# A change to a kernel

A Trainium2 kernel in Tile. Each change is traced through the code before it is run; then its result is given, and at the end why.

## The inputs

From the reference program:

~~~python
D_MODEL = 2048
BATCH = 1
SEQ = 256
DEPTH = 2
HEAD_DIM = 128
ROPE_THETA = 10000.0
LN_EPS = 1e-5
Q_BLOCK = 128
NSA_HEADS = D_MODEL // (2 * HEAD_DIM)
NSA_KV_HEADS = 2
CMP_BLOCK = 32
CMP_STRIDE = 16
SEL_BLOCK = 64
N_SELECT = 16
NSA_WINDOW = 512
NSA_Q_BLOCK = 64
SWA_HEADS = D_MODEL // (2 * HEAD_DIM)
SWA_KV_HEADS = 2
SWA_WINDOW = 128
DIL_HEADS = D_MODEL // HEAD_DIM
DIL_PATTERNS = ((128, 1), (512, 4), (2048, 16))
D_FF = 4 * D_MODEL
DN_ALPHA = (2 * DEPTH) ** 0.25
DN_BETA = (8 * DEPTH) ** -0.25
N_EVEN = (DEPTH + 1) // 2
N_ODD = DEPTH // 2
NSA_Q = NSA_HEADS * HEAD_DIM
NSA_KV = NSA_KV_HEADS * HEAD_DIM
SWA_Q = SWA_HEADS * HEAD_DIM
SWA_KV = SWA_KV_HEADS * HEAD_DIM
EVEN_WIDTHS = (NSA_Q, 3 * NSA_KV, 3 * NSA_KV, 3 * NSA_HEADS, SWA_Q, SWA_KV, SWA_KV)
EVEN_IN = sum(EVEN_WIDTHS)
EVEN_OUT = NSA_Q + SWA_Q
DIL_QKV = 3 * DIL_HEADS * HEAD_DIM
ODD_IN = len(DIL_PATTERNS) * DIL_QKV
ODD_OUT = DIL_HEADS * HEAD_DIM
~~~

The reference program's inputs, by name, type and shape:

~~~text
x: float32 [1, 256, 2048]
positions: int32 [1, 256]
e_w_in: float32 [1, 2048, 4120]
e_w_o: float32 [1, 2048, 2048]
nsa_pe_k: float32 [1, 32, 128]
nsa_pe_v: float32 [1, 32, 128]
nsa_ck_w1: float32 [1, 4096, 128]
nsa_ck_w2: float32 [1, 128, 128]
nsa_cv_w1: float32 [1, 4096, 128]
nsa_cv_w2: float32 [1, 128, 128]
swa_sinks: float32 [1, 8]
o_w_in: float32 [1, 2048, 18432]
o_w_o: float32 [1, 2048, 2048]
ln1_g: float32 [2, 2048]
ln1_b: float32 [2, 2048]
mlp_w1: float32 [2, 2048, 8192]
mlp_w2: float32 [2, 8192, 2048]
ln2_g: float32 [2, 2048]
ln2_b: float32 [2, 2048]
~~~

## The kernel

This version passes the check below.

~~~python
import math
from collections import deque
from contextlib import ExitStack
from fractions import Fraction
import numpy as np
import concourse.bass as bass
import concourse.tile as tile
from concourse import mybir
from concourse._compat import with_exitstack
F32 = mybir.dt.float32
F32R = mybir.dt.float32r
I32 = mybir.dt.int32
AF = mybir.ActivationFunctionType
OP = mybir.AluOpType
AX = mybir.AxisListType
D, T, DH, FF = 2048, 256, 128, 8192
ALPHA = 4.0 ** 0.25
SCALE = DH ** -0.5
EPS = 1e-5
NEG = -1e38
BIG = 3e38
MAGIC = 12582912.0
CM_A = 0
CM_B = 384
CM_C = 640
CM_V = 672
CM_0 = 674
CM_1 = CM_0 + 512
CM_2 = CM_1 + 128
CM_I = CM_2 + 128
CM_F = CM_I + 128
CM_S = CM_F + 1
CM_N = CM_S + 1
RAW_BUFS = 6
W_BUFS = 3
def shape_constants():
    c = np.zeros((128, CM_N), np.float32)
    q = np.arange(128)[:, None]
    neg = np.float32(NEG)
    def mask(ok):
        return np.where(ok, np.float32(0), neg)
    k1, k2 = np.arange(128)[None, :], np.arange(256)[None, :]
    c[:, CM_A:CM_A + 128] = mask(k1 <= q)
    c[:, CM_A + 128:CM_A + 384] = mask(k2 <= q + 128)
    c[:, CM_B:CM_B + 256] = mask((k2 <= q + 128) & (q + 128 - k2 < 128))
    n = np.arange(16)[None, :]
    for t in range(2):
        c[:, CM_C + 16 * t:CM_C + 16 * t + 16] = mask((16 * n + 31 <= q + 128 * t) & (n < 15))
        c[:, CM_V + t] = (q[:, 0] + 128 * t >= 31)
    pos = np.arange(256)
    tt = 4 * (pos % 64) + pos // 64
    for t in range(2):
        tq = tt[128 * t:128 * t + 128][:, None]
        c[:, CM_0 + 256 * t:CM_0 + 256 * t + 256] = mask((tt[None, :] <= tq) & (tq - tt[None, :] < 129))
    tq, tk = tt[:128][:, None], tt[None, :128]
    c[:, CM_1:CM_1 + 128] = mask((tq % 4 == tk % 4) & (tk <= tq))
    c[:, CM_2:CM_2 + 128] = mask((tq % 16 == tk % 16) & (tk <= tq))
    c[:, CM_I:CM_I + 128] = np.eye(128)
    inv = (10000.0 ** (-np.arange(0, 128, 2) / 128)).astype(np.float32)
    c[:, CM_F] = np.concatenate([inv, inv])
    c[:, CM_S] = np.where(np.arange(128) < 64, 2 * np.pi, -2 * np.pi)
    return c
def turn_pieces(n):
    pi = Fraction(31415926535897932384626433832795028841971693993751058209749445923078164, 10 ** 70)
    rest, out = 1 / (2 * pi), []
    for _ in range(n):
        m, e = math.frexp(float(rest))
        p = math.ldexp(round(math.ldexp(m, 12)), e - 12)
        out.append(p)
        rest -= Fraction(p)
    return out
@with_exitstack
def tile_hybrid_trunk(ctx: ExitStack, tc: tile.TileContext, x, positions, e_w_in, e_w_o, nsa_pe_k, nsa_pe_v,
                      nsa_ck_w1, nsa_ck_w2, nsa_cv_w1, nsa_cv_w2, swa_sinks, o_w_in, o_w_o,
                      ln1_g, ln1_b, mlp_w1, mlp_w2, ln2_g, ln2_b, consts, out):
    nc = tc.nc
    pe, act, dve, pool = nc.tensor, nc.scalar, nc.vector, nc.gpsimd
    cp = ctx.enter_context(tc.tile_pool(name="cp", bufs=1))
    big = ctx.enter_context(tc.tile_pool(name="big", bufs=1))
    wp = ctx.enter_context(tc.tile_pool(name="wp", bufs=W_BUFS))
    ap = ctx.enter_context(tc.tile_pool(name="ap", bufs=2))
    ps = ctx.enter_context(tc.tile_pool(name="ps", bufs=6, space=bass.MemoryType.PSUM))
    pm = ctx.enter_context(tc.tile_pool(name="pm", bufs=2, space=bass.MemoryType.PSUM))
    cst = cp.tile([128, CM_N], F32, name="cst")
    nc.scalar.dma_start(cst, consts)
    ident = cst[:, CM_I:CM_I + 128]
    later = deque()
    def tick(n):
        while n > 0 and later:
            try:
                next(later[0])
                n -= 1
            except StopIteration:
                later.popleft()
    def drain():
        while later:
            tick(1)
    def bank(name):
        return pm.tile([128, 512], F32, name=name, tag="m")
    def hi_lo(hi, lo, src):
        act.copy(hi, src)
        dve.tensor_tensor(lo, src, hi.bitcast(F32), op=OP.subtract)
    def pair():
        return big.tile([128, 16, 2, T], F32R, name="xc")
    def hpair():
        return big.tile([128, 16, 2, T], F32R, name="hc")
    def transposed(xc, src, c, t, n=4):
        tp = bank("tp").rearrange("p (j q) -> p j q", j=4)
        for j in range(n):
            pe.transpose(tp[:, j], src[:, (c + j) * 128:(c + j + 1) * 128], ident)
        ts = slice(t * 128, t * 128 + 128)
        hi_lo(xc[:, c:c + n, 0, ts], xc[:, c:c + n, 1, ts], tp[:, :n])
    def w_chunks(w, row0, segs, order=range(16), before=None, ticks=1):
        n = sum(b for _, b in segs)
        ck = 4 if n <= 256 else 2
        order = list(order)
        for i in range(0, 16, ck):
            if before is not None:
                before(order[i:i + ck])
            r0 = row0 + order[i] * 128
            raw = wp.tile([128, ck, n], F32, name="raw", bufs=RAW_BUFS)
            o = 0
            for c0, b in segs:
                nc.sync.dma_start(raw[:, :, o:o + b], w[r0:r0 + ck * 128, c0:c0 + b]
                                  .rearrange("(a p) n -> p a n", p=128))
                o += b
            wh = wp.tile([128, ck, n], F32R, name="wh")
            wl = wp.tile([128, ck, n], F32R, name="wl")
            hi_lo(wh, wl, raw)
            for k in range(ck):
                yield order[i + k], i + k == 0, i + k == 15, wh[:, k], wl[:, k]
            tick(ticks)
    def gemm_tok(xc, w, row0, segs, **kw):
        n = sum(b for _, b in segs)
        acc = [ps.tile([128, 512], F32, name="acc")[:, :n] for _ in range(2)]
        for kt, first, last, wh, wl in w_chunks(w, row0, segs, **kw):
            for t in range(2):
                a, b = xc[:, kt, 0, t * 128:(t + 1) * 128], xc[:, kt, 1, t * 128:(t + 1) * 128]
                pe.matmul(acc[t], lhsT=a, rhs=wh, start=first, stop=False)
                pe.matmul(acc[t], lhsT=a, rhs=wl, start=False, stop=False)
                pe.matmul(acc[t], lhsT=b, rhs=wh, start=False, stop=last)
        return acc
    def gemm_feat(xc, w, row0, col0, n, **kw):
        acc = [ps.tile([128, 512], F32, name="acc") for _ in range(n // 128)]
        for kt, first, last, wh, wl in w_chunks(w, row0, [(col0, n)], **kw):
            for f in range(n // 128):
                fs = slice(f * 128, (f + 1) * 128)
                if not last:
                    pe.matmul(acc[f], lhsT=wh[:, fs], rhs=xc[:, kt], start=first, stop=False)
                pe.matmul(acc[f][:, 0:T], lhsT=wl[:, fs], rhs=xc[:, kt, 0], start=False, stop=False)
                if last:
                    pe.matmul(acc[f], lhsT=wh[:, fs], rhs=xc[:, kt], start=False, stop=True)
        return acc
    def join(dst, acc):
        act.copy(dst, acc[:, T:2 * T])
        dve.tensor_tensor(dst, acc[:, 0:T], dst, op=OP.add)
    xnat = big.tile([128, 2, D], F32, name="xnat", tag="hc")
    for c in range(4):
        for t in range(2):
            nc.sync.dma_start(xnat[:, t, c * 512:(c + 1) * 512], x[0, t * 128:(t + 1) * 128, c * 512:(c + 1) * 512])
    xr = big.tile([128, 2, D], F32, name="xr")
    xp = x[0].rearrange("(v b) c -> b v c", b=4)
    sk = cp.tile([128, 8], F32, name="sk")
    nsk = cp.tile([128, 8], F32, name="nsk")
    half = cp.tile([128, 1], F32, name="half")
    neghalf = cp.tile([128, 1], F32, name="neghalf")
    cosT = cp.tile([128, 2, T], F32, name="cosT")
    sinT = cp.tile([128, 2, T], F32, name="sinT")
    def side_loads():
        pool.dma_start(sk, swa_sinks.to_broadcast([128, 8]))
        for b in range(4):
            pool.dma_start(xr[(b % 2) * 64:(b % 2) * 64 + 64, b // 2, :], xp[b])
        dve.memset(half, math.pi / 2)
        dve.memset(neghalf, -0.5)
        dve.tensor_scalar(nsk, sk, -1.0, None, op0=OP.mult)
        yield
    def tables():
        posi = big.tile([128, T], I32, name="posi", tag="sgb")
        pool.dma_start(posi, positions.to_broadcast([128, T]))
        t2 = lambda nm, dt=F32: ap.tile([128, T], dt, name=nm, tag="t2", bufs=T_BUFS)
        ang, al, ah, tot = t2("ang"), t2("al"), t2("ah", F32R), t2("tot")
        dve.tensor_copy(ang, posi)
        dve.tensor_scalar(ang, ang, cst[:, CM_F:CM_F + 1], None, op0=OP.mult)
        dve.tensor_copy(ah, ang)
        dve.tensor_tensor(al, ang, ah.bitcast(F32), op=OP.subtract)
        yield
        c = turn_pieces(5)
        terms = [(ah.bitcast(F32), v) for v in c] + [(al, v) for v in c[:4]]
        terms.sort(key=lambda z: abs(z[1]))
        for i, (a, v) in enumerate(terms):
            it = big.tile([128, T], I32, name="it", tag="sgb")
            dve.tensor_scalar(it, a, v, None, op0=OP.mult)
            fr = ang if i else tot
            dve.scalar_tensor_tensor(fr, a, v, it, op0=OP.mult, op1=OP.subtract)
            if i:
                dve.tensor_tensor(tot, tot, fr, op=OP.add)
            yield
        f, fa = al, ah.bitcast(F32)
        dve.tensor_scalar(ang, tot, MAGIC, MAGIC, op0=OP.add, op1=OP.subtract)
        dve.tensor_tensor(f, tot, ang, op=OP.subtract)
        dve.tensor_scalar(f, f, 0.4999999, -0.4999999, op0=OP.min, op1=OP.max)
        fa = t2("fa")
        dve.scalar_tensor_tensor(fa, f, -1.0, f, op0=OP.mult, op1=OP.max)
        act.activation(sinT[:, 0], f, AF.Sin, scale=cst[:, CM_S:CM_S + 1])
        act.activation(cosT[:, 0], fa, AF.Sin, bias=half, scale=-2 * math.pi)
        yield
        for z in (sinT, cosT):
            dve.tensor_copy(z[:, 1].rearrange("p (b v) -> p b v", b=4), z[:, 0].rearrange("p (v b) -> p b v", b=4))
        yield
    def rope(dst, perm):
        h = dst.shape[1]
        A = ap.tile([128, h, T], F32, name="ropeA", tag="t2", bufs=T_BUFS)
        B = ap.tile([128, h, T], F32, name="ropeB", tag="t2", bufs=T_BUFS)
        dve.tensor_tensor(A, dst, cosT[:, perm][:, None].to_broadcast([128, h, T]), op=OP.mult)
        for o, i in ((0, 64), (64, 0)):
            dve.tensor_tensor(B[o:o + 64], dst[i:i + 64], sinT[i:i + 64, perm][:, None].to_broadcast([64, h, T]),
                              op=OP.mult)
            if i:
                yield
        dve.tensor_tensor(dst, A, B, op=OP.add)
        yield
    def qk(n=4):
        return ap.tile([128, n, T], F32, name="qk", bufs=4)
    def vv(n=512):
        return ap.tile([128, 2, n], F32, name="vv", bufs=3)
    def feat(xc, w, col0, n, roped, perm, **kw):
        dst = qk(n // 128)
        acc = gemm_feat(xc, w, 0, col0, n, **kw)
        for f in range(n // 128):
            join(dst[:, f], acc[f])
        for f in roped:
            later.append(rope(dst[:, f:f + 2], perm))
        return dst
    def softmax_exp(s, negm, l):
        act.activation(s, s, AF.Exp, bias=negm, scale=-1.0, accum_out=l)
    def masked(dst, src, mask, init, negm):
        dve.tensor_tensor_reduce(dst, src, mask, -SCALE, init, OP.add, OP.min, negm)
    def put_o(oc, h, po, perm):
        d = (oc[:, h, 0], oc[:, h, 1])
        if perm:
            d = [z.rearrange("p (b v) -> p b v", b=4) for z in d]
            po = po.rearrange("p (v b) -> p b v", b=4)
        hi_lo(d[0], d[1], po)
    def slab():
        return big.tile([128, 8, 512], F32, name="slab", tag="sgb")
    def probs_T():
        return ap.tile([128, 4, 128], F32, name="pT", bufs=3)
    e_in = e_w_in[0]
    xc = pair()
    def first(kts):
        for t in range(2):
            transposed(xc, xnat[:, t], kts[0], t, len(kts))
    later.append(side_loads())
    later.append(tables())
    acc = gemm_tok(xc, e_in, 0, [(2048, 256), (3864, 256)], before=first)
    vS, bv = vv(256), vv(256)
    for t in range(2):
        act.copy(vS[:, t], acc[t][:, 0:256])
        act.copy(bv[:, t], acc[t][:, 256:512])
    vW = vv(256)
    gate = cp.tile([128, 2, 24], F32, name="gate")
    acc = gemm_tok(xc, e_in, 0, [(2304, 280)])
    for t in range(2):
        act.copy(vW[:, t], acc[t][:, 0:256])
        dve.tensor_scalar(gate[:, t], acc[t][:, 256:280], -80.0, None, op0=OP.max)
    def gates():
        act.activation(gate, gate, AF.Exp, scale=-1.0)
        dve.tensor_scalar(gate, gate, 1.0, None, op0=OP.add)
        dve.reciprocal(gate, gate)
        yield
    gq = gate.rearrange("p q (h b) -> p b h q", b=3)
    drain()
    kcT = cp.tile([128, 2, 16], F32, name="kcT")
    pool.memset(kcT, 0.0)
    vc = cp.tile([16, 2, 128], F32, name="vc")
    pool.memset(vc, 0.0)
    def compress(src, pe_in, w1, w2, finish):
        pen = ap.tile([32, 128], F32, name="pen", bufs=1)
        pool.dma_start(pen, pe_in)
        w2s = ap.tile([128, 128], F32, name="w2s", bufs=1)
        pool.dma_start(w2s, w2)
        tp = bank("tp")
        pe.transpose(tp[:, 0:32], pen, cst[0:32, CM_I:CM_I + 32])
        peT = ap.tile([128, 32], F32, name="peT", bufs=1)
        act.copy(peT, tp[:, 0:32])
        ph = bank("ph")
        yield
        blk = big.tile([128, 2, 16, 2, 15], F32, name="blk", tag="sgb")
        for a in range(2):
            for g in range(2):
                dve.tensor_tensor(blk[:, a, :, g], src[:, g, 16 * a:16 * a + 240].rearrange("p (n s) -> p s n", s=16),
                                  peT[:, 16 * a:16 * a + 16][:, :, None].to_broadcast([128, 16, 15]), op=OP.add)
            for j in range(16):
                if j % 8 == 0:
                    wr = wp.tile([128, 8, 128], F32, name="wr", tag="raw", bufs=RAW_BUFS)
                    r0 = (a * 16 + j) * 128
                    nc.sync.dma_start(wr, w1[r0:r0 + 1024].rearrange("(j d) o -> d j o", d=128))
                pe.matmul(ph[:, 0:30], lhsT=wr[:, j % 8], rhs=blk[:, a, j], start=a == 0 and j == 0,
                          stop=a == 1 and j == 15)
                if j % 8 == 7:
                    yield
        u = ap.tile([128, 30], F32, name="u")
        v = ap.tile([128, 30], F32, name="v")
        h = ap.tile([128, 30], F32, name="h")
        act.copy(h, ph[:, 0:30])
        dve.tensor_tensor(u, h, h, op=OP.mult)
        dve.tensor_tensor(u, u, h, op=OP.mult)
        dve.scalar_tensor_tensor(u, u, 0.044715, h, op0=OP.mult, op1=OP.add)
        act.activation(v, u, AF.Tanh, scale=math.sqrt(2.0 / math.pi))
        dve.tensor_scalar(v, v, 1.0, 0.5, op0=OP.add, op1=OP.mult)
        dve.tensor_tensor(h, v, h, op=OP.mult)
        yield
        finish(h, w2s)
        yield
    def finish_k(h, w2s):
        pk = bank("pk")
        pe.matmul(pk[:, 0:30], lhsT=w2s, rhs=h, start=True, stop=True)
        act.copy(kcT[:, :, 0:15], pk[:, 0:30].rearrange("p (g n) -> p g n", g=2))
    def finish_v(h, w2s):
        pv = bank("pv")
        for g in range(2):
            pe.matmul(pv[0:15, g * 128:(g + 1) * 128], lhsT=h[:, g * 15:(g + 1) * 15], rhs=w2s, start=True, stop=True)
        act.copy(vc[0:15], pv[0:15, 0:256].rearrange("p (g n) -> p g n", g=2))
    def swa(qT, g):
        nm = ap.tile([128, 8], F32, name="nm")
        l = ap.tile([128, 8], F32, name="l")
        S = slab()
        for h in range(4):
            sc = bank("sc")
            pe.matmul(sc[:, 0:128], lhsT=qT[:, h, 0:128], rhs=bkT[:, g, 0:128], start=True, stop=True)
            pe.matmul(sc[:, 128:384], lhsT=qT[:, h, 128:256], rhs=bkT[:, g, 0:256], start=True, stop=True)
            s = S[:, h]
            hs = nsk[:, 4 * g + h:4 * g + h + 1]
            for t, cs, cm in ((0, slice(0, 128), CM_A), (1, slice(128, 384), CM_B)):
                i = 2 * h + t
                masked(s[:, cs], sc[:, cs], cst[:, cm:cm + 128 * (t + 1)], hs, nm[:, i:i + 1])
                softmax_exp(s[:, cs], nm[:, i:i + 1], l[:, i:i + 1])
            yield
        e = ap.tile([128, 8], F32, name="e")
        dve.tensor_tensor(e.rearrange("p (h q) -> p h q", q=2), nm.rearrange("p (h q) -> p h q", q=2),
                          sk[:, 4 * g:4 * g + 4][:, :, None].to_broadcast([128, 4, 2]), op=OP.add)
        act.activation(e, e, AF.Exp)
        dve.tensor_tensor(l, l, e, op=OP.add)
        r = ap.tile([128, 8], F32, name="r")
        dve.reciprocal(r, l)
        for h in range(4):
            s = S[:, h]
            dve.tensor_scalar(s[:, 0:128], s[:, 0:128], r[:, 2 * h:2 * h + 1], None, op0=OP.mult)
            dve.tensor_scalar(s[:, 128:384], s[:, 128:384], r[:, 2 * h + 1:2 * h + 2], None, op0=OP.mult)
            tp = bank("tp").rearrange("p (j q) -> p j q", j=4)
            for j in range(3):
                pe.transpose(tp[:, j], s[:, j * 128:(j + 1) * 128], ident)
            pT = probs_T()
            act.copy(pT[:, 0:3], tp[:, 0:3])
            yield
            po = bank("po")
            pe.matmul(po[:, 0:256], lhsT=bv[:, 0, g * 128:(g + 1) * 128], rhs=pT[:, 0:2], start=True, stop=False)
            pe.matmul(po[:, 128:256], lhsT=bv[:, 1, g * 128:(g + 1) * 128], rhs=pT[:, 2], start=False, stop=True)
            put_o(oc, 8 + 4 * g + h, po[:, 0:256], True)
            yield
    def nsa(qT, g):
        gs = slice(4 * g, 4 * g + 4)
        scc = bank("scc")
        for h in range(4):
            for t in range(2):
                i = 2 * h + t
                pe.matmul(scc[:, i * 16:(i + 1) * 16], lhsT=qT[:, h, t * 128:(t + 1) * 128], rhs=kcT[:, g],
                          start=True, stop=True)
        c = ap.tile([128, 8, 16], F32, name="c")
        dve.tensor_tensor(c.rearrange("p (h q) n -> p h q n", q=2),
                          scc[:, 0:128].rearrange("p (h q n) -> p h q n", q=2, n=16),
                          cst[:, CM_C:CM_C + 32].rearrange("p (q n) -> p q n", q=2)[:, None].to_broadcast([128, 4, 2, 16]),
                          op=OP.add)
        cm = ap.tile([128, 8], F32, name="cm")
        dve.tensor_reduce(cm, c, axis=AX.X, op=OP.max)
        dve.tensor_tensor(c, c, cm[:, :, None].to_broadcast([128, 8, 16]), op=OP.subtract)
        act.activation(c, c, AF.Exp, scale=SCALE)
        yield
        cl = ap.tile([128, 8], F32, name="cl")
        dve.tensor_reduce(cl, c, axis=AX.X, op=OP.add)
        dve.reciprocal(cl, cl)
        cl2 = cl.rearrange("p (h q) -> p h q", q=2)
        dve.tensor_tensor(cl2, cl2, gq[:, 0, gs], op=OP.mult)
        dve.tensor_tensor(cl2, cl2, cst[:, CM_V:CM_V + 2][:, None].to_broadcast([128, 4, 2]), op=OP.mult)
        dve.tensor_tensor(c, c, cl[:, :, None].to_broadcast([128, 8, 16]), op=OP.mult)
        yield
        S = slab()
        L = ap.tile([128, 4, 2, 2], F32, name="nl")
        nm = ap.tile([128, 4, 2, 2], F32, name="nnm")
        for h in range(4):
            for t in range(2):
                n = 128 * (t + 1)
                sc = bank("sc")
                s = S[:, 2 * h + t]
                q = qT[:, h, t * 128:(t + 1) * 128]
                for b, k in ((0, kA[:, 2 + g]), (1, kW[:, g])):
                    pe.matmul(sc[:, b * n:(b + 1) * n], lhsT=q, rhs=k[:, :n], start=True, stop=True)
                m = cst[:, CM_A + 128 * t:CM_A + 128 * t + n]
                for b in range(2):
                    bs = slice(b * n, (b + 1) * n)
                    masked(s[:, bs], sc[:, bs], m, BIG, nm[:, h, b, t:t + 1])
                    softmax_exp(s[:, bs], nm[:, h, b, t:t + 1], L[:, h, b, t:t + 1])
                yield
        dve.reciprocal(L, L)
        for h in range(4):
            l = L[:, h]
            dve.tensor_tensor(l, l, gq[:, 1:3, 4 * g + h], op=OP.mult)
            pTa, pTb = probs_T(), probs_T()
            tpa = bank("tpa").rearrange("p (j q) -> p j q", j=4)
            tpb = bank("tpb").rearrange("p (j q) -> p j q", j=4)
            for t in range(2):
                n = 128 * (t + 1)
                s = S[:, 2 * h + t]
                for b in range(2):
                    dve.tensor_scalar(s[:, b * n:(b + 1) * n], s[:, b * n:(b + 1) * n], l[:, b, t:t + 1], None,
                                      op0=OP.mult)
                    pe.transpose(tpa[:, 2 * b + t], s[:, b * n:b * n + 128], ident)
                    if t:
                        pe.transpose(tpb[:, b], s[:, b * n + 128:b * n + 256], ident)
                pe.transpose(tpb[0:16, 2 + t], c[:, 2 * h + t], ident)
            act.copy(pTa, tpa)
            act.copy(pTb[:, 0:2], tpb[:, 0:2])
            act.copy(pTb[0:16, 2:4], tpb[0:16, 2:4])
            yield
            po = bank("po")
            gw = slice(g * 128, (g + 1) * 128)
            pe.matmul(po[:, 0:256], lhsT=vS[:, 0, gw], rhs=pTa[:, 0:2], start=True, stop=False)
            pe.matmul(po[:, 0:256], lhsT=vW[:, 0, gw], rhs=pTa[:, 2:4], start=False, stop=False)
            pe.matmul(po[:, 0:256], lhsT=vc[:, g], rhs=pTb[0:16, 2:4], start=False, stop=False)
            pe.matmul(po[:, 128:256], lhsT=vS[:, 1, gw], rhs=pTb[:, 0], start=False, stop=False)
            pe.matmul(po[:, 128:256], lhsT=vW[:, 1, gw], rhs=pTb[:, 1], start=False, stop=True)
            put_o(oc, 4 * g + h, po[:, 0:256], True)
            yield
    kv = feat(xc, e_in, 1536, 512, (0,), 0)
    kW, vcT = kv[:, 0:2], kv[:, 2:4]
    later.append(compress(vcT, nsa_pe_v[0], nsa_cv_w1[0], nsa_cv_w2[0], finish_v))
    kA = feat(xc, e_in, 1024, 512, (0, 2), 0)
    later.append(compress(kA, nsa_pe_k[0], nsa_ck_w1[0], nsa_ck_w2[0], finish_k))
    later.append(gates())
    bkT = feat(xc, e_in, 3608, 256, (0,), 0, ticks=2)
    oc = hpair()
    for g in range(2):
        later.append(swa(feat(xc, e_in, 2584 + 512 * g, 512, (0, 2), 0, ticks=2), g))
    for g in range(2):
        later.append(nsa(feat(xc, e_in, 512 * g, 512, (0, 2), 0, ticks=3), g))
    st = [cp.tile([128, 4, 6], F32, name=f"st{t}") for t in range(2)]
    def add_to(acc, nb, fac, stats):
        for t in range(2):
            z = xr[:, t, nb * 512:(nb + 1) * 512]
            dve.scalar_tensor_tensor(z, z, fac, acc[t], op0=OP.mult, op1=OP.add)
            if stats:
                dve.bn_stats(st[t][:, nb], z)
    def load_gb(g_in, b_in, i):
        gb = big.tile([128, 2, D], F32, name="gb", tag="sgb")
        pool.dma_start(gb[:, 0], g_in[i:i + 1].to_broadcast([128, D]))
        pool.dma_start(gb[:, 1], b_in[i:i + 1].to_broadcast([128, D]))
        return gb
    def layer_norm(gb, each):
        mv = [ap.tile([128, 2], F32, name=f"mv{t}") for t in range(2)]
        rs = [ap.tile([128, 1], F32, name=f"rs{t}") for t in range(2)]
        for t in range(2):
            dve.bn_aggr(mv[t], st[t])
            dve.tensor_scalar(mv[t][:, 1:2], mv[t][:, 1:2], EPS, None, op0=OP.add)
            pool.tensor_tensor(rs[t], mv[t][:, 1:2], neghalf, op=OP.pow)
        for c in range(4):
            cs = slice(c * 512, (c + 1) * 512)
            for t in range(2):
                z = xr[:, t, cs]
                dve.scalar_tensor_tensor(z, z, mv[t][:, 0:1], gb[:, 0, cs], op0=OP.subtract, op1=OP.mult)
                dve.scalar_tensor_tensor(z, z, rs[t], gb[:, 1, cs], op0=OP.mult, op1=OP.add)
                each(c, t)
    def project(w, order, done, gin, bin_, i):
        def before(kts):
            if kts[0] in done:
                drain()
        gb = None
        for nb in range(4):
            acc = gemm_tok(oc, w, 0, [(nb * 512, 512)], order=order, before=before, ticks=4)
            if gb is None:
                gb = load_gb(gin, bin_, i)
            add_to(acc, nb, ALPHA, True)
        xc = pair()
        layer_norm(gb, lambda c, t: transposed(xc, xr[:, t], 4 * c, t))
        return xc
    def mlp(xc, w1, w2):
        for f in range(4):
            hc = hpair()
            def square(z, k):
                dve.scalar_tensor_tensor(z, z, 0.0, z, op0=OP.max, op1=OP.mult)
                hi_lo(hc[:, k:k + 2, 0], hc[:, k:k + 2, 1], z)
                yield
            for nb in range(4):
                acc = gemm_feat(xc, w1, 0, f * 2048 + nb * 512, 512)
                for i in range(2):
                    z = ap.tile([128, 2, T], F32, name="z", tag="t2", bufs=T_BUFS)
                    for j in range(2):
                        join(z[:, j], acc[2 * i + j])
                    later.append(square(z, 4 * nb + 2 * i))
            for nb in range(4):
                acc = gemm_tok(hc, w2, f * 2048, [(nb * 512, 512)],
                               before=lambda kts: drain() if kts[0] >= 12 else None)
                add_to(acc, nb, ALPHA if f == 0 else 1.0, f == 3)
    xc = project(e_w_o[0], list(range(8, 16)) + list(range(8)), (4,), ln1_g, ln1_b, 0)
    gb = load_gb(ln2_g, ln2_b, 0)
    mlp(xc, mlp_w1[0], mlp_w2[0])
    xc = pair()
    layer_norm(gb, lambda c, t: transposed(xc, xr[:, t], 4 * c, t))
    o_in = o_w_in[0]
    oc = hpair()
    def dilated_scores(qT, kT, g, s, nm):
        for h in range(4):
            sc = bank("sc")
            n = 256 if g == 0 else 128
            o = (0, 256, 384)[g]
            for t in range(2):
                i = 2 * h + t
                ks = slice(0, 256) if g == 0 else slice(t * 128, t * 128 + 128)
                pe.matmul(sc[:, t * n:(t + 1) * n], lhsT=qT[:, h, t * 128:(t + 1) * 128], rhs=kT[:, h, ks],
                          start=True, stop=True)
                mo = (CM_0 + 256 * t, CM_1, CM_2)[g]
                masked(s[:, i, o:o + n], sc[:, t * n:(t + 1) * n], cst[:, mo:mo + n],
                       BIG if g == 0 else nm[:, g - 1, i:i + 1], nm[:, g, i:i + 1])
            yield
    def dilated_exp(s, nm, r):
        l = ap.tile([128, 8], F32, name="l")
        for i in range(8):
            softmax_exp(s[:, i], nm[:, 2, i:i + 1], l[:, i:i + 1])
            if i % 2:
                yield
        dve.reciprocal(r, l)
    def dilated_out(s, r, V, hb):
        for h in range(4):
            pTa = ap.tile([128, 2, 2, 128], F32, name="pT", bufs=3)
            pTb = ap.tile([128, 2, 2, 128], F32, name="pT", bufs=3)
            for t in range(2):
                i = 2 * h + t
                dve.tensor_scalar(s[:, i], s[:, i], r[:, i:i + 1], None, op0=OP.mult)
                tp = bank("tp").rearrange("p (j q) -> p j q", j=4)
                for j in range(4):
                    pe.transpose(tp[:, j], s[:, i, j * 128:(j + 1) * 128], ident)
                act.copy(pTa[:, :, t], tp[:, 0:2])
                act.copy(pTb[:, :, t], tp[:, 2:4])
            yield
            po = bank("po")
            hc = slice(h * 128, (h + 1) * 128)
            pe.matmul(po[:, 0:256], lhsT=V[0][:, 0, hc], rhs=pTa[:, 0], start=True, stop=False)
            pe.matmul(po[:, 0:256], lhsT=V[0][:, 1, hc], rhs=pTa[:, 1], start=False, stop=False)
            for t in range(2):
                for g in (1, 2):
                    pe.matmul(po[:, t * 128:(t + 1) * 128], lhsT=V[g][:, t, hc], rhs=pTb[:, g - 1, t],
                              start=False, stop=t == 1 and g == 2)
            put_o(oc, 4 * hb + h, po[:, 0:256], False)
            yield
    for hb in range(4):
        s = None
        for g in range(3):
            col = g * 6144 + hb * 512
            qT = feat(xc, o_in, col, 512, (0, 2), 1, ticks=2)
            kT = feat(xc, o_in, col + 2048, 512, (0, 2), 1, ticks=2)
            if s is None:
                drain()
                s = slab()
                nm = ap.tile([128, 3, 8], F32, name="nm3")
                r = ap.tile([128, 8], F32, name="r")
            later.append(dilated_scores(qT, kT, g, s, nm))
        later.append(dilated_exp(s, nm, r))
        V = []
        for g in range(3):
            acc = gemm_tok(xc, o_in, 0, [(g * 6144 + 4096 + hb * 512, 512)], ticks=2)
            v = vv()
            V.append(v)
            for t in range(2):
                act.copy(v[:, t], acc[t])
        later.append(dilated_out(s, r, V, hb))
    xc = project(o_w_o[0], list(range(16)), (12,), ln1_g, ln1_b, 1)
    gb = load_gb(ln2_g, ln2_b, 1)
    mlp(xc, mlp_w1[1], mlp_w2[1])
    ov = out[0].rearrange("(v b) c -> b v c", b=4)
    def store(c, t):
        cs = slice(c * 512, (c + 1) * 512)
        for u in range(2):
            nc.sync.dma_start(ov[2 * t + u][:, cs], xr[u * 64:(u + 1) * 64, t, cs])
    layer_norm(gb, store)
T_BUFS = 6
_INS = ['x', 'positions', 'e_w_in', 'e_w_o', 'nsa_pe_k', 'nsa_pe_v', 'nsa_ck_w1', 'nsa_ck_w2', 'nsa_cv_w1',
        'nsa_cv_w2', 'swa_sinks', 'o_w_in', 'o_w_o', 'ln1_g', 'ln1_b', 'mlp_w1', 'mlp_w2', 'ln2_g', 'ln2_b']
def kernel(**inputs):
    import concourse.bacc as _bacc
    from concourse.bass_utils import run_bass_kernel_spmd as _run
    nc = _bacc.Bacc("TRN2", target_bir_lowering=False, num_devices=1)
    arrays, args = {}, []
    given = [(n, np.ascontiguousarray(inputs[n])) for n in _INS] + [("consts", shape_constants())]
    for name, a in given:
        arrays[f"in_{name}_dram"] = a
        args.append(nc.dram_tensor(f"in_{name}_dram", a.shape, mybir.dt.from_np(a.dtype), kind="ExternalInput").ap())
    args.append(nc.dram_tensor("out_0_dram", (1, T, D), F32, kind="ExternalOutput").ap())
    with tile.TileContext(nc) as tc:
        tile_hybrid_trunk(tc, *args)
    r = _run(nc, [arrays], core_ids=[0])
    return r.results[0]["out_0_dram"]
~~~

## The check

Each version is built for the chip and then run in the instruction-level simulator with its race detector on. The run must end, and the outputs must be finite and agree with the reference within bounds. A version can fail by a data race, a semaphore race, a deadlock, NaN or inf, wrong values, a read of memory that it has not written, or a refusal by the build. The simulator fills memory that was never written with NaN and refuses most reads of bytes that still belong to an earlier tile. Tile gives a tile its slot at its first write; tiles of one tag take their slots in the order in which the code first writes them, while other ready work may be reordered; a deadlock over slots is found when the kernel is built.

## Change 1, to the kernel above

~~~diff
--- before.py
+++ after.py
@@ -20,17 +20,18 @@
 NEG = -1e38
 BIG = 3e38
 MAGIC = 12582912.0
-CM_A = 0
-CM_B = 384
-CM_C = 640
-CM_V = 672
-CM_0 = 674
+CM_I = 0
+CM_F = 128
+CM_S = 129
+CM_H = 130
+CM_A = 130
+CM_B = CM_A + 384
+CM_C = CM_B + 256
+CM_V = CM_C + 32
+CM_0 = CM_V + 2
 CM_1 = CM_0 + 512
 CM_2 = CM_1 + 128
-CM_I = CM_2 + 128
-CM_F = CM_I + 128
-CM_S = CM_F + 1
-CM_N = CM_S + 1
+CM_N = CM_2 + 128
 RAW_BUFS = 6
 W_BUFS = 3
 def shape_constants():
@@ -82,7 +83,7 @@
     ps = ctx.enter_context(tc.tile_pool(name="ps", bufs=6, space=bass.MemoryType.PSUM))
     pm = ctx.enter_context(tc.tile_pool(name="pm", bufs=2, space=bass.MemoryType.PSUM))
     cst = cp.tile([128, CM_N], F32, name="cst")
-    nc.scalar.dma_start(cst, consts)
+    nc.scalar.dma_start(cst[:, :CM_H], consts[:, :CM_H])
     ident = cst[:, CM_I:CM_I + 128]
     later = deque()
     def tick(n):
@@ -155,7 +156,7 @@
         act.copy(dst, acc[:, T:2 * T])
         dve.tensor_tensor(dst, acc[:, 0:T], dst, op=OP.add)
     xnat = big.tile([128, 2, D], F32, name="xnat", tag="hc")
-    for c in range(4):
+    def load_x(c):
         for t in range(2):
             nc.sync.dma_start(xnat[:, t, c * 512:(c + 1) * 512], x[0, t * 128:(t + 1) * 128, c * 512:(c + 1) * 512])
     xr = big.tile([128, 2, D], F32, name="xr")
@@ -167,16 +168,18 @@
     cosT = cp.tile([128, 2, T], F32, name="cosT")
     sinT = cp.tile([128, 2, T], F32, name="sinT")
     def side_loads():
-        pool.dma_start(sk, swa_sinks.to_broadcast([128, 8]))
+        nc.sync.dma_start(cst[:, CM_H:], consts[:, CM_H:])
+        nc.sync.dma_start(sk, swa_sinks.to_broadcast([128, 8]))
+        dve.tensor_scalar(nsk, sk, -1.0, None, op0=OP.mult)
+        yield
         for b in range(4):
-            pool.dma_start(xr[(b % 2) * 64:(b % 2) * 64 + 64, b // 2, :], xp[b])
+            nc.sync.dma_start(xr[(b % 2) * 64:(b % 2) * 64 + 64, b // 2, :], xp[b])
+            yield
+    def tables():
+        posi = big.tile([128, T], I32, name="posi", tag="sgb")
         dve.memset(half, math.pi / 2)
         dve.memset(neghalf, -0.5)
-        dve.tensor_scalar(nsk, sk, -1.0, None, op0=OP.mult)
-        yield
-    def tables():
-        posi = big.tile([128, T], I32, name="posi", tag="sgb")
-        pool.dma_start(posi, positions.to_broadcast([128, T]))
+        nc.scalar.dma_start(posi, positions.to_broadcast([128, T]))
         t2 = lambda nm, dt=F32: ap.tile([128, T], dt, name=nm, tag="t2", bufs=T_BUFS)
         ang, al, ah, tot = t2("ang"), t2("al"), t2("ah", F32R), t2("tot")
         dve.tensor_copy(ang, posi)
@@ -244,14 +247,17 @@
     def slab():
         return big.tile([128, 8, 512], F32, name="slab", tag="sgb")
     def probs_T():
-        return ap.tile([128, 4, 128], F32, name="pT", bufs=3)
+        return ap.tile([128, 4, 128], F32, name="pT", bufs=P_BUFS)
     e_in = e_w_in[0]
     xc = pair()
+    load_x(0)
     def first(kts):
         for t in range(2):
             transposed(xc, xnat[:, t], kts[0], t, len(kts))
+        if kts[0] % 4 == 2 and kts[0] < 14:
+            load_x(kts[0] // 4 + 1)
+    later.append(tables())
     later.append(side_loads())
-    later.append(tables())
     acc = gemm_tok(xc, e_in, 0, [(2048, 256), (3864, 256)], before=first)
     vS, bv = vv(256), vv(256)
     for t in range(2):
@@ -269,7 +275,6 @@
         dve.reciprocal(gate, gate)
         yield
     gq = gate.rearrange("p q (h b) -> p b h q", b=3)
-    drain()
     kcT = cp.tile([128, 2, 16], F32, name="kcT")
     pool.memset(kcT, 0.0)
     vc = cp.tile([16, 2, 128], F32, name="vc")
@@ -343,20 +348,27 @@
         dve.tensor_tensor(l, l, e, op=OP.add)
         r = ap.tile([128, 8], F32, name="r")
         dve.reciprocal(r, l)
-        for h in range(4):
+        P = {}
+        def probs(h):
             s = S[:, h]
             dve.tensor_scalar(s[:, 0:128], s[:, 0:128], r[:, 2 * h:2 * h + 1], None, op0=OP.mult)
             dve.tensor_scalar(s[:, 128:384], s[:, 128:384], r[:, 2 * h + 1:2 * h + 2], None, op0=OP.mult)
             tp = bank("tp").rearrange("p (j q) -> p j q", j=4)
             for j in range(3):
                 pe.transpose(tp[:, j], s[:, j * 128:(j + 1) * 128], ident)
-            pT = probs_T()
+            pT = P[h] = probs_T()
             act.copy(pT[:, 0:3], tp[:, 0:3])
-            yield
+        def values(h):
+            pT = P.pop(h)
             po = bank("po")
             pe.matmul(po[:, 0:256], lhsT=bv[:, 0, g * 128:(g + 1) * 128], rhs=pT[:, 0:2], start=True, stop=False)
             pe.matmul(po[:, 128:256], lhsT=bv[:, 1, g * 128:(g + 1) * 128], rhs=pT[:, 2], start=False, stop=True)
             put_o(oc, 8 + 4 * g + h, po[:, 0:256], True)
+        for h in range(5):
+            if h < 4:
+                probs(h)
+            if h:
+                values(h - 1)
             yield
     def nsa(qT, g):
         gs = slice(4 * g, 4 * g + 4)
@@ -402,10 +414,11 @@
                     softmax_exp(s[:, bs], nm[:, h, b, t:t + 1], L[:, h, b, t:t + 1])
                 yield
         dve.reciprocal(L, L)
-        for h in range(4):
+        P = {}
+        def probs(h):
             l = L[:, h]
             dve.tensor_tensor(l, l, gq[:, 1:3, 4 * g + h], op=OP.mult)
-            pTa, pTb = probs_T(), probs_T()
+            pTa, pTb = P[h] = probs_T(), probs_T()
             tpa = bank("tpa").rearrange("p (j q) -> p j q", j=4)
             tpb = bank("tpb").rearrange("p (j q) -> p j q", j=4)
             for t in range(2):
@@ -421,7 +434,8 @@
             act.copy(pTa, tpa)
             act.copy(pTb[:, 0:2], tpb[:, 0:2])
             act.copy(pTb[0:16, 2:4], tpb[0:16, 2:4])
-            yield
+        def values(h):
+            pTa, pTb = P.pop(h)
             po = bank("po")
             gw = slice(g * 128, (g + 1) * 128)
             pe.matmul(po[:, 0:256], lhsT=vS[:, 0, gw], rhs=pTa[:, 0:2], start=True, stop=False)
@@ -430,6 +444,11 @@
             pe.matmul(po[:, 128:256], lhsT=vS[:, 1, gw], rhs=pTb[:, 0], start=False, stop=False)
             pe.matmul(po[:, 128:256], lhsT=vW[:, 1, gw], rhs=pTb[:, 1], start=False, stop=True)
             put_o(oc, 4 * g + h, po[:, 0:256], True)
+        for h in range(5):
+            if h < 4:
+                probs(h)
+            if h:
+                values(h - 1)
             yield
     kv = feat(xc, e_in, 1536, 512, (0,), 0)
     kW, vcT = kv[:, 0:2], kv[:, 2:4]
@@ -437,12 +456,12 @@
     kA = feat(xc, e_in, 1024, 512, (0, 2), 0)
     later.append(compress(kA, nsa_pe_k[0], nsa_ck_w1[0], nsa_ck_w2[0], finish_k))
     later.append(gates())
-    bkT = feat(xc, e_in, 3608, 256, (0,), 0, ticks=2)
+    bkT = feat(xc, e_in, 3608, 256, (0,), 0)
     oc = hpair()
     for g in range(2):
-        later.append(swa(feat(xc, e_in, 2584 + 512 * g, 512, (0, 2), 0, ticks=2), g))
+        later.append(swa(feat(xc, e_in, 2584 + 512 * g, 512, (0, 2), 0), g))
     for g in range(2):
-        later.append(nsa(feat(xc, e_in, 512 * g, 512, (0, 2), 0, ticks=3), g))
+        later.append(nsa(feat(xc, e_in, 512 * g, 512, (0, 2), 0), g))
     st = [cp.tile([128, 4, 6], F32, name=f"st{t}") for t in range(2)]
     def add_to(acc, nb, fac, stats):
         for t in range(2):
@@ -452,8 +471,8 @@
                 dve.bn_stats(st[t][:, nb], z)
     def load_gb(g_in, b_in, i):
         gb = big.tile([128, 2, D], F32, name="gb", tag="sgb")
-        pool.dma_start(gb[:, 0], g_in[i:i + 1].to_broadcast([128, D]))
-        pool.dma_start(gb[:, 1], b_in[i:i + 1].to_broadcast([128, D]))
+        nc.sync.dma_start(gb[:, 0], g_in[i:i + 1].to_broadcast([128, D]))
+        nc.sync.dma_start(gb[:, 1], b_in[i:i + 1].to_broadcast([128, D]))
         return gb
     def layer_norm(gb, each):
         mv = [ap.tile([128, 2], F32, name=f"mv{t}") for t in range(2)]
@@ -529,9 +548,11 @@
                 yield
         dve.reciprocal(r, l)
     def dilated_out(s, r, V, hb):
-        for h in range(4):
-            pTa = ap.tile([128, 2, 2, 128], F32, name="pT", bufs=3)
-            pTb = ap.tile([128, 2, 2, 128], F32, name="pT", bufs=3)
+        P = {}
+        def probs(h):
+            pTa = ap.tile([128, 2, 2, 128], F32, name="pT", bufs=P_BUFS)
+            pTb = ap.tile([128, 2, 2, 128], F32, name="pT", bufs=P_BUFS)
+            P[h] = pTa, pTb
             for t in range(2):
                 i = 2 * h + t
                 dve.tensor_scalar(s[:, i], s[:, i], r[:, i:i + 1], None, op0=OP.mult)
@@ -540,7 +561,8 @@
                     pe.transpose(tp[:, j], s[:, i, j * 128:(j + 1) * 128], ident)
                 act.copy(pTa[:, :, t], tp[:, 0:2])
                 act.copy(pTb[:, :, t], tp[:, 2:4])
-            yield
+        def values(h):
+            pTa, pTb = P.pop(h)
             po = bank("po")
             hc = slice(h * 128, (h + 1) * 128)
             pe.matmul(po[:, 0:256], lhsT=V[0][:, 0, hc], rhs=pTa[:, 0], start=True, stop=False)
@@ -550,13 +572,18 @@
                     pe.matmul(po[:, t * 128:(t + 1) * 128], lhsT=V[g][:, t, hc], rhs=pTb[:, g - 1, t],
                               start=False, stop=t == 1 and g == 2)
             put_o(oc, 4 * hb + h, po[:, 0:256], False)
+        for h in range(5):
+            if h < 4:
+                probs(h)
+            if h:
+                values(h - 1)
             yield
     for hb in range(4):
         s = None
         for g in range(3):
             col = g * 6144 + hb * 512
-            qT = feat(xc, o_in, col, 512, (0, 2), 1, ticks=2)
-            kT = feat(xc, o_in, col + 2048, 512, (0, 2), 1, ticks=2)
+            qT = feat(xc, o_in, col, 512, (0, 2), 1)
+            kT = feat(xc, o_in, col + 2048, 512, (0, 2), 1)
             if s is None:
                 drain()
                 s = slab()
@@ -566,7 +593,7 @@
         later.append(dilated_exp(s, nm, r))
         V = []
         for g in range(3):
-            acc = gemm_tok(xc, o_in, 0, [(g * 6144 + 4096 + hb * 512, 512)], ticks=2)
+            acc = gemm_tok(xc, o_in, 0, [(g * 6144 + 4096 + hb * 512, 512)])
             v = vv()
             V.append(v)
             for t in range(2):
@@ -582,6 +609,7 @@
             nc.sync.dma_start(ov[2 * t + u][:, cs], xr[u * 64:(u + 1) * 64, t, cs])
     layer_norm(gb, store)
 T_BUFS = 6
+P_BUFS = 4
 _INS = ['x', 'positions', 'e_w_in', 'e_w_o', 'nsa_pe_k', 'nsa_pe_v', 'nsa_ck_w1', 'nsa_ck_w2', 'nsa_cv_w1',
         'nsa_cv_w2', 'swa_sinks', 'o_w_in', 'o_w_o', 'ln1_g', 'ln1_b', 'mlp_w1', 'mlp_w2', 'ln2_g', 'ln2_b']
 def kernel(**inputs):
~~~

### Trace

1. The hunks in order.
   - The `CM_*` columns are renumbered: identity 0, `CM_F` 128, `CM_S` 129, and masks from 130.
   - The `cst` load is cut in two at `CM_H`. The second half moves into `side_loads` on the sync queue.
   - `xnat` (tag `hc`) is loaded by `load_x(c)`, called from `first`.
   - `side_loads` gains yields and is queued after `tables`. `half` and `neghalf` are set in `tables`, and `posi` loads on the scalar queue.
   - `pT` goes from 3 to `P_BUFS` = 4 slots.
   - The `drain()` before `kcT` is removed.
   - `swa`, `nsa` and `dilated_out` become `probs(h)`/`values(h-1)` pipelines with 5 yields.
   - `ticks=2` and `ticks=3` are dropped to 1 in the even and dilated projections.
   - `load_gb` moves to the sync queue.

2. Columns. `CM_A`=130, `CM_B`=514, `CM_C`=770, `CM_V`=802, `CM_0`=804, `CM_1`=1316, `CM_2`=1444 and `CM_N`=1572. The old total was 674+512+128+128+128+2 = 1572. Widths 384, 256, 32, 2, 512, 128 and 128 leave no overlap. The first DMA covers 0..129, which holds all that `ident`, `CM_F` and `CM_S` read.

3. `x` loads. With n=512, `ck` is 2, so the groups start at 0, 2, 4, and so on to 14. `load_x(0)` gives columns 0..511, which are chunks 0..3. Group 2 calls `load_x(1)`, group 6 `load_x(2)` and group 10 `load_x(3)`. Chunk 4 is read at the group after `load_x(1)` and chunk 12 at the group after `load_x(3)`. Every quarter is written before it is read.

4. Queue work. `tick(1)` advances the head of `later` by one yield. `tables` has 1+9+1+1 = 12 yields and `side_loads` 1+4 = 5, so 17 in all. The first two GEMMs have 8 chunks each, giving 16 ticks, and the `kv` GEMM supplies the rest. All later closures sit behind these in the FIFO, so `rope` finds `cosT`, and `swa` finds `nsk` and the masks. Removing the drain does no harm here.

5. Yields of the rest: `rope` 2, `compress` 1+4+1+1 = 7, `gates` 1, `swa` 4+5 = 9, `nsa` 1+1+8+5 = 15. A `feat` with n=512 now gives 8 ticks, and with n=256 it gives 4.
   - After `kv`, the queue holds rope 2 and compress 7, so 9.
   - `kA` runs 8, leaving 1. Adding 4+7+1 makes 13.
   - `bkT` runs 4, leaving 9. Adding 2 makes 11.
   - The first `swa` query runs 8, leaving 3. Adding 4+9 makes 16.
   - The second runs 8, leaving 8 of `swa(0)`. Adding 4+9 makes 21.
   - The first `nsa` query runs 8 and finishes `swa(0)`. The 13 left plus 4+15 make 32.
   - The second runs 8: 4 rope yields and the 4 score yields of `swa(1)`. The 24 left plus 19 make 43.

6. Can the `qk` tag (4 slots) lock? The second `swa` query is its fifth tile. `kv`, `kA`, `bkT` and the first query are still held, and three of that query's score steps are traced later. Those steps need `sc` banks, the slab, `nm` and `l`, none of which waits on the fifth tile. Ready work may be reordered past the waiting join. The sixth and seventh tiles take the slots of `bkT` and the second query, freed by the scores of `swa(1)`, which likewise need no later `qk` tile. No cycle appears.

7. `pT` slots. In `nsa`, `probs(h)` takes two while `values(h-1)` still holds two, which is 4 of 4. `probs(h+1)` follows `values(h-1)` in the code. `tpa`, `tpb` and `po` pass through the two `m` banks in turn, each copied out by work that needs no later bank. This closes.

8. Does `project` read `oc` only after the closures have written it? Its order is `list(range(8, 16)) + list(range(8))`, `ticks=4`, and `before` drains only for `kts[0] in done` with `done` = `(4,)`. The groups are [8,9], [10,11], [12,13], [14,15], [0,1], [2,3], [4,5], [6,7].
   - [8,9] and [10,11] come from `swa(0)`, which is finished.
   - [12,13] comes after 8 ticks. `swa(1)` needed 5, so it is written.
   - [0,1] comes after 16 ticks and has no drain.

9. Ticks needed for heads 0 and 1: 5 for the rest of `swa(1)`, 4 for the ropes of the first `nsa` query, 1+1+8 for its compressed part and scores, then `values(0)` in the second pipeline step and `values(1)` in the third. Head 0 needs 5+4+10+2 = 21 and head 1 needs 22, but only 16 have run. For [2,3], heads 2 and 3 need 23 and 24 against 20. The drain comes only at [4,5].

10. Cross-check against the old counts. The old backlog after the first `swa` query was 4+12 = 16. The next feat gave 16 ticks, clearing it. The same held for `swa(1)` with 24 ticks, and for `nsa(0)`'s 4+18 = 22 with 24 ticks. So heads 0..3 were written before `project`, which is exactly what `done=(4,)` assumes. With one tick per chunk that assumption no longer holds.

11. What the early read meets. `a, b = xc[:, kt, 0, ...], xc[:, kt, 1, ...]` with `xc`=`oc` and kt=0 is traced before `put_o(oc, 0, ...)`. Dependencies follow traced accesses, so no wait on that later write can arise; the write becomes ordered after the read instead. The `oc` tile already owns the `hc` slot through the `swa` writes, but rows 0..3 (bytes 0..8191 per partition) have not been written as `oc`. They last held `xnat`, 16 KiB per partition in the same slot. This is a read of another tile's stale bytes.

12. Remaining places. `load_gb` follows the drain and is a plain broadcast load with no cast, which is legal on sync. In the dilated part, an explicit `drain()` stands before each slab, and `project` there uses `done` = `(12,)`, a drain before the last heads. Heads 0..11 are complete through the drains of the `hb` loop. Nothing there comes sooner than step 11.

13. Weighing. The premature read of `oc` heads 0..3 is fixed by the trace order and so holds on every schedule. The `qk` slot wait is only a possible concern and closes on reordering. The forecast is a refused read of bytes that `oc` has not written.

Verdict before the run: it reads memory that it has not written, or goes out of bounds (chance of passing: 4 in 100).

### Result

The version read memory that it had not written, or went out of bounds.

~~~text
RuntimeError: Attempt to read data for sbuf tensor hc_1108 (id: 165) accessed memory that's potentially conflicting with
  - xnat_75 (line 158, id: 7)
~~~

## Trying a fix

Steps 9 to 11 found it: `hc_1108` is `oc`, read at `kt` 0 before any `put_o(oc, 0, ...)`; `xnat_75` is the slot's earlier tile. The drain for `done` = `(4,)` comes two groups late. The dilated `(12,)` still precedes its unfinished heads.

~~~diff
--- before.py
+++ after.py
@@ -520,5 +520,5 @@
                                before=lambda kts: drain() if kts[0] >= 12 else None)
                 add_to(acc, nb, ALPHA if f == 0 else 1.0, f == 3)
-    xc = project(e_w_o[0], list(range(8, 16)) + list(range(8)), (4,), ln1_g, ln1_b, 0)
+    xc = project(e_w_o[0], list(range(8, 16)) + list(range(8)), (0,), ln1_g, ln1_b, 0)
     gb = load_gb(ln2_g, ln2_b, 0)
     mlp(xc, mlp_w1[0], mlp_w2[0])
~~~

Before group [0,1] 16 of the 43 queued yields have run; the drain now traces the other 27, so heads 0 to 7 are written before their reads. Heads 8 to 15 were already in time. Those closures use `pm` banks while the projection holds two of six `ps` banks, and `gb` still comes after them. A second fault hidden by the first remains possible, chiefly in the dilated part, where the recount finds none. Chance of passing: 92 in 100.

The patched version passed the check.

The run confirms that the late drain was the only fault that this check could see, the dilated part included; the patched version was not run on a chip. The patch cures the fault, since the heads are now traced before they are read. The full drain goes further than [0,1] needs: 8 yields would finish `nsa(0)`, and the other 19 belong to ropes and `nsa(1)`, whose heads are read from [4,5]. Their interleaving with the groups [0,1] and [2,3] is given up.

## Why change 1 failed

The rule comes from the code: generators in `later` are traced only by `tick` or `drain`, and a read traced before its producer cannot wait for it.

In the passing kernel `ticks=3` in the last `nsa` query gave 24 ticks against a backlog of 22, so heads 0..3 were finished before `project`.

By the code a chip would be harmed too: the projection would multiply leftover `x` data (not run).

The trace in hindsight. Steps 8 and 9 decided it: the group order, the late drain, and the ticks run against the ticks needed. Step 10 recounts correctly why the old `done` had been enough. The first result settles the slot doubt of step 6 for the build: the program reached the simulator, so no deadlock over `qk` was found. It says nothing of the dilated part in step 12, which lies after the failing read; the patched version's pass bears that step out within the check.

To carry over. When a change lowers the ticks or adds yields in deferred generators, recount the backlog at each consumer and check that ticks or a drain have traced the writes of every head before its first read, not only of those that the old backlog left open.
